# A change to a kernel

A Trainium2 kernel in Tile for eight cores. Each change is traced through the code before it is run; then its result is given, and at the end why.

## The inputs

From the reference program:

~~~python
D_MODEL = 1024
BATCH = 1
SEQ = 256
DEPTH = 1
GLA_HEADS = 4
GLA_DK = D_MODEL // 8
GLA_DV = D_MODEL // 4
GLA_LOWRANK = 16
GLA_GATE_NORM = 16.0
GLA_CHUNK = 64
MOBA_HEADS = 8
MOBA_HD = D_MODEL // 8
MOBA_BLOCK = 256
MOBA_TOPK = 3
MOBA_Q_CHUNK = 16
ROPE_THETA = 500000.0
ROPE_DIM = MOBA_HD // 4
PEER_HEADS = 8
PEER_NKEYS = 128
PEER_N_EXPERTS = PEER_NKEYS * PEER_NKEYS
PEER_DKEY = 256
PEER_TOPK = 16
PEER_TOKEN_CHUNK = 128
DEEPNORM_ALPHA = (2.0 * DEPTH) ** 0.25
DEEPNORM_BETA = (8.0 * DEPTH) ** -0.25
LN_EPS = 1e-5
RMS_EPS = 1e-6
NEG_INF = -1e30
GLA_QK_W = GLA_HEADS * GLA_DK
GLA_V_W = GLA_HEADS * GLA_DV
MOBA_W = MOBA_HEADS * MOBA_HD
IN_SPLITS = (GLA_QK_W, GLA_QK_W, GLA_V_W, GLA_V_W, GLA_LOWRANK, MOBA_W, MOBA_W, MOBA_W, D_MODEL, D_MODEL)
IN_IS_VALUE = (False, False, True, False, False, False, False, True, False, False)
IN_WIDTH = sum(IN_SPLITS)
IN_SPLIT_POINTS = tuple(int(v) for v in np.cumsum(IN_SPLITS)[:-1])
def setup_float32(seed: int = 0) -> dict:
    key = jax.random.key(0)
    ks = jax.random.split(key, 16)
    f32 = jnp.float32
    def nrm(k, shape, s):
        return jax.random.normal(k, shape, f32) * s
    col_scale = jnp.concatenate([jnp.full((w,), DEEPNORM_BETA if is_v else 1.0, f32)
                                 for w, is_v in zip(IN_SPLITS, IN_IS_VALUE)])
    return {
        "x": nrm(ks[0], (BATCH, SEQ, D_MODEL), 1.0),
        "w_in": nrm(ks[1], (DEPTH, D_MODEL, IN_WIDTH), D_MODEL ** -0.5) * col_scale,
        "gla_w_decay": nrm(ks[2], (DEPTH, GLA_LOWRANK, GLA_QK_W), GLA_LOWRANK ** -0.5),
        "gla_b_decay": nrm(ks[3], (DEPTH, GLA_QK_W), 0.1),
        "gla_norm_g": 1.0 + nrm(ks[4], (DEPTH, GLA_DV), 0.02),
        "w_out": nrm(ks[5], (DEPTH, D_MODEL, D_MODEL), D_MODEL ** -0.5 * DEEPNORM_BETA),
        "ln1_g": 1.0 + nrm(ks[6], (DEPTH, D_MODEL), 0.02),
        "ln1_b": nrm(ks[7], (DEPTH, D_MODEL), 0.02),
        "peer_w_q": nrm(ks[8], (DEPTH, D_MODEL, PEER_HEADS * PEER_DKEY), D_MODEL ** -0.5),
        "peer_sub_keys": nrm(ks[9], (DEPTH, 2, PEER_NKEYS, PEER_DKEY // 2), (PEER_DKEY // 2) ** -0.5),
        "peer_u": nrm(ks[10], (DEPTH, PEER_N_EXPERTS, D_MODEL), D_MODEL ** -0.5),
        "peer_v": nrm(ks[11], (DEPTH, PEER_N_EXPERTS, D_MODEL), DEEPNORM_BETA),
        "ln2_g": 1.0 + nrm(ks[12], (DEPTH, D_MODEL), 0.02),
        "ln2_b": nrm(ks[13], (DEPTH, D_MODEL), 0.02),
    }
def setup_float32(seed=0):
    import zlib
    import numpy as np
    out = dict(_drawn_inputs(seed))
    spreads = {}
    factors = {'gla_norm_g': 3.701, 'ln2_g': 2.89, 'ln2_b': 2.747}
    for name, (base, spread) in spreads.items():
        noise = np.random.default_rng([zlib.crc32(name.encode()), seed]).standard_normal(out[name].shape)
        drawn = base * np.exp(spread * noise) if base else spread * noise
        out[name] = __import__('jax').numpy.asarray(drawn.astype(out[name].dtype))
    for name, factor in factors.items():
        out[name] = (out[name] * factor).astype(out[name].dtype)
    return out
def setup_inputs():
    return {k: jnp.asarray(v).astype(jnp.bfloat16) for k, v in setup_float32(0).items()}
~~~

## The kernel

This version passes the check below. Parts that the changes do not touch are left out, as marked.

~~~python
from contextlib import ExitStack
import numpy as np
import ml_dtypes
import concourse.bass as bass
import concourse.tile as tile
from concourse import mybir
from concourse.kernels.custom_comms.mesh import (
    tile_mesh_allgather_device,
    tile_mesh_alltoall_device,
)
BF = mybir.dt.bfloat16
F32 = mybir.dt.float32
U32 = mybir.dt.uint32
U16 = mybir.dt.uint16
ALU = mybir.AluOpType
ACT = mybir.ActivationFunctionType
AX = mybir.AxisListType
ET = mybir.EngineType
GROUPS = [list(range(8))]
LISTS = "R (S k) f -> S (R k) f"
GATES = "R p S f -> S p R f"
ALPHA = 2.0 ** 0.25
LN_EPS = 1e-5
RMS_EPS = 1e-6
T = 256
D = 1024
BIG = -1e30
NC1, NC2 = 48, 52
NCAND = NC1 + NC2
def input_shard_spec():
    return {
        "peer_u": (None, ("core_a", "core_b", "hbm"), None),
        "peer_v": (None, ("core_a", "core_b", "hbm"), None),
    }
def _consts():
# ... lines 36 to 44 left out
    p = np.arange(128)
    swap = np.zeros((128, 32), np.float32)
    for m in range(32):
        swap[(m + 16) % 32, m] = 1.0
    ident = np.eye(128, dtype=np.float32)
    sel = np.zeros((128, 4, 64), np.float32)
# ... lines 51 to 55 left out
    grp = p // 4
    blk = (grp[:, None] == grp[None, :]).astype(np.float32) / float(D)
    c["cb"] = np.concatenate(
        [
            ident,
            swap,
            caus,
            np.full((128, 128), 1.0 / 256.0),
# ... lines 64 to 72 left out
    c["cm"] = np.concatenate([np.zeros((128, 128)), qmask], 1).astype(ml_dtypes.bfloat16)
    return c
def kernel(tc, ins, outs):
    nc = tc.nc
    out = outs[0]
    x, w_in = ins["x"], ins["w_in"]
    consts = _consts()
    cb_d = nc.inline_tensor(consts["cb"], name="cbt")
    cm_d = nc.inline_tensor(consts["cm"], name="cmt")
    rope_d = nc.inline_tensor(consts["rope"], name="ropet")
    V = nc.vector
    A_ = nc.scalar
    G_ = nc.gpsimd
    PE = nc.tensor
    with ExitStack() as ctx:
        wp = ctx.enter_context(tc.tile_pool(name="wp", bufs=1))
        mixctx = ctx.enter_context(ExitStack())
        ps = ctx.enter_context(tc.tile_pool(name="ps", bufs=8, space=bass.MemoryType.PSUM))
        mix = mixctx.enter_context(tc.tile_pool(name="mix", bufs=1))
        pool = [mix]
        ctx.enter_context(tc.manual_schedule(engines={ET.PE, ET.Activation, ET.DVE, ET.SP}))
        _n = [0]
        def psum(shape, dt=F32):
            _n[0] += 1
            return ps.tile(shape, dt, name="ps%d" % _n[0], tag="ps")
        def st(shape, dt, name):
            return pool[0].tile(shape, dt, name=name)
        cb = wp.tile([128, cb_d.shape[1]], BF, name="cb")
        NE, NF = 128, 352
        cu = wp.tile([128, 256], U32, name="cu")
        qmask = wp.tile([128, 256], BF, name="qmask")
        rope = wp.tile([32, 512], F32, name="rope")
        o = 0
        def cut(tile_, n):
            nonlocal o
            r = tile_[:, o : o + n]
            o += n
            return r
        ident = cut(cb, 128)
        swap = cut(cb, 32)
        caus = cut(cb, 64)
        ones = cut(cb, 128)
        sel = cut(cb, 256).rearrange("p (q m) -> p q m", q=4)
        maskh = cut(cb, 128).rearrange("p (h k) -> p h k", h=8)
        tsel = cut(cb, 16)
        blk16 = cut(cb, 128)
        blk = wp.tile([128, 128], F32, name="blk")
        identf = wp.tile([128, 128], F32, name="identf")
        iotaX = [wp.tile([128, 128, 4], BF, name="iotaX%d" % j) for j in range(2)]
        G_.iota(cu[:], [[0, 2], [1, 128]], base=0, channel_multiplier=0)
        for j in range(2):
            G_.iota(
                iotaX[j][:], [[1, 128], [0, 4]], base=j, channel_multiplier=0, allow_small_or_imprecise_dtypes=True
            )
        x_sb = mix.tile([128, 2, D], BF, name="x_sb")
        A_.dma_start(out=cb[:, 0:NE], in_=cb_d[:, 0:NE])
        for tt in range(2):
            A_.dma_start(out=x_sb[:, tt, :], in_=x[0, tt * 128 : (tt + 1) * 128, :])
        A_.preload_act_table_set("natural_log_exp_and_others")
        G_.dma_start(out=rope[:], in_=rope_d[:, :])
        G_.dma_start(out=qmask[:], in_=cm_d[:, :])
        warm = wp.tile([128, 256], BF, name="warm")
        V.memset(warm[:], 0.0)
        def keep_warm(n):
            p_w = psum([128, 256])
            for _ in range(n):
                PE.matmul(p_w[:], lhsT=warm[:, 0:128], rhs=warm[:], start=True, stop=True)
        keep_warm(15)
        pid = nc.sync.partition_id()
        role = nc.partition_id() % 2
        hA = pid // 2
        odd = pid % 2
        W = {}
        def load_w(nm, off, n):
            W[nm] = mix.tile([128, 8, n], BF, name="w_" + nm)
            nc.sync.dma_start(
                out=W[nm][:], in_=w_in[0, :, bass.ds(off, n)].rearrange("(k p) c -> p k c", p=128)
            )
        load_w("lr", 3072, 16)
        load_w("1", hA * 256 + odd * 2064 + 1024, 256)
        wdec = wp.tile([16, 128], BF, name="wdec")
        nc.sync.dma_start(out=wdec[:], in_=ins["gla_w_decay"][0, :, bass.ds(hA * 128, 128)])
        bg = wp.tile([128, 3], BF, name="bg")
        nc.sync.dma_start(
            out=bg[:, 0:1], in_=ins["gla_b_decay"][0, bass.ds(hA * 128, 128)].rearrange("(p o) -> p o", o=1)
        )
        nc.sync.dma_start(out=bg[:, 1:3], in_=ins["gla_norm_g"][0].rearrange("(h p) -> p h", p=128))
        nc.sync.dma_start(out=cb[:, NE:NF], in_=cb_d[:, NE:NF])
        load_w("2", hA * 128 + odd * (hA * 128 + 4112), 256)
        load_w("3", hA * 128 + odd * (hA * 128 + 4624) + 512, 256)
        load_w("4", hA * 256 + odd * 5136 + 2048, 256)
        load_w("5", hA * 256 + 6160, 256)
        wout = wp.tile([128, 2, D], BF, name="wout")
# ... lines 166 to 168 left out
        u_sb = wp.tile([128, 16, D], BF, name="u_sb")
        v_sb = wp.tile([128, 16, D], BF, name="v_sb")
        wq = wp.tile([128, 8, 256], BF, name="wq")
        uT = wp.tile([128, 8, 16, 128], BF, name="uT")
        def load_u(j):
            nc.sync.dma_start(
                out=u_sb[:, 2 * j : 2 * j + 2, :],
                in_=ins["peer_u"][0, 256 * j : 256 * j + 256, :].rearrange("(i p) d -> p i d", p=128),
            )
        def load_u1(i):
            nc.sync.dma_start(out=u_sb[:, i, :], in_=ins["peer_u"][0, 128 * i : 128 * i + 128, :])
        def load_v(j):
            nc.sync.dma_start(
                out=v_sb[:, 2 * j : 2 * j + 2, :],
                in_=ins["peer_v"][0, 256 * j : 256 * j + 256, :].rearrange("(i p) d -> p i d", p=128),
            )
# ... lines 185 to 187 left out
        xo = wp.tile([128, 256], BF, name="xo")
        gbv = {}
        keys = wp.tile([128, 2, 128], BF, name="keys")
        nc.sync.dma_start(out=cb[:, NF:], in_=cb_d[:, NF:])
        nc.sync.dma_start(out=keys[:], in_=ins["peer_sub_keys"][0].rearrange("q k c -> k q c"))
        load_u(0)
        def load_gb(nms):
            for nm in nms:
                gbv[nm] = wp.tile([128, 256], BF, name="r_" + nm)
                for tt in range(2):
                    nc.sync.dma_start(
                        out=gbv[nm][64 * tt : 64 * tt + 64, :],
                        in_=ins[nm][0, :].rearrange("(q f) -> q f", q=4)[None, :, :].broadcast_to([16, 4, 256]),
                    )
        load_gb(("ln1_g", "ln1_b"))
        load_u(1)
        for tt in range(2):
# ... lines 205 to 209 left out
        scanm = st([128, T], F32, "scanm")
        G_.memset(scanm[:], 1.0)
        AT = st([128, 2, T], BF, "AT")
        G_.memset(AT[:], 0.0)
        G_.tensor_copy(identf[:], ident)
        G_.tensor_copy(blk[:], blk16)
        eps = wp.tile([128, 2], F32, name="eps")
        G_.memset(eps[:, 0:1], RMS_EPS)
        G_.memset(eps[:, 1:2], LN_EPS)
        xT = st([128, 8, T], BF, "xT")
        for tt in range(2):
            pt = [psum([128, 4, 128], BF) for _ in range(2)]
            for k in range(8):
                PE.transpose(pt[k // 4][:, k % 4, :], x_sb[:, tt, k * 128 : (k + 1) * 128], ident)
            V.tensor_copy(xT[:, 0:4, tt * 128 : tt * 128 + 128], pt[0][:])
            A_.activation(xT[:, 4:8, tt * 128 : tt * 128 + 128], pt[1][:], ACT.Copy)
        def proj(nm, c0=0, m=128, dst=None, ks=range(8)):
            p_ = psum([m, T]) if dst is None else dst
            for k in ks:
                PE.matmul(
                    p_[:] if dst is None else dst,
                    lhsT=W[nm][:, k, c0 : c0 + m],
                    rhs=xT[:, k, :],
                    start=(k == 0),
                    stop=(k == 7),
                )
            return p_
        def pair(nm):
            p_ = psum([128, 2, T])
            for j in range(2):
                proj(nm, 128 * j, 128, p_[:, j, :])
            return p_
        def values(nm, tts=(0, 1), r=None):
            r = r or [psum([128, 256]) for _ in range(2)]
            for tt in tts:
                for k in range(8):
                    PE.matmul(
                        r[tt][:],
                        lhsT=xT[:, k, tt * 128 : (tt + 1) * 128],
                        rhs=W[nm][:, k, :],
                        start=(k == 0),
                        stop=(k == 7),
                    )
            return r
        SC = 128.0 ** -0.5
        yT = st([128, 2, T], BF, "yT")
        rsc = st([128, 2], F32, "rsc")
        mh, sqy = (st([128, 2], F32, n_) for n_ in ("mh", "sqy"))
        def newton():
            V.tensor_tensor(sqy[:], rsc[:], rsc[:], ALU.mult)
            V.tensor_tensor(sqy[:], sqy[:], mh[:], ALU.mult)
            V.scalar_tensor_tensor(rsc[:], sqy[:], 1.5, rsc[:], ALU.add, ALU.mult)
        def gla():
            bd32 = st([128, 3], F32, "bd32")
            V.tensor_copy(bd32[:], bg[:])
            p_lr = proj("lr", 0, 16)
            lrT = st([16, T], BF, "lrT")
            V.tensor_copy(lrT[:], p_lr[:])
            p_z = psum([128, T])
            PE.matmul(p_z[:], lhsT=wdec[:], rhs=lrT[:], start=True, stop=True)
            az = st([128, T], F32, "az")
            A_.activation(az[:], p_z[:], ACT.Abs, bias=bd32[:, 0:1])
            zm = st([128, T], F32, "zm")
            V.tensor_scalar(zm[:], p_z[:], bd32[:, 0:1], 0.0, ALU.add, ALU.min)
            A_.activation(az[:], az[:], ACT.Exp, scale=-1.0)
            A_.activation(az[:], az[:], ACT.Ln, bias=1.0)
            ld = st([128, T], F32, "ld")
            V.tensor_tensor(ld[:], zm[:], az[:], ALU.subtract)
            bc = st([128, T], F32, "bc")
            V.tensor_tensor_scan(bc[:], scanm[:], ld[:], 0.0, ALU.mult, ALU.add)
            bcv = bc[:].rearrange("p (n c) -> p n c", c=64)
            S16 = 1.0 / 16.0
            keep_warm(4)
            p_v = values("1")
            v_t = st([128, 2, 256], BF, "v_t")
            for tt in range(2):
                A_.activation(v_t[:, tt], p_v[tt][:], ACT.Copy)
            p_q = proj("2")
            p_k = proj("3")
            di = st([128, 4, 64], F32, "di")
            V.tensor_tensor(di[:], bcv, bcv[:, :, 31:32].broadcast_to([128, 4, 64]), ALU.subtract)
            eq = st([128, T], F32, "eq")
            ek = st([128, T], F32, "ek")
            diF = di[:].rearrange("p n c -> p (n c)")
            A_.activation(eq[:], diF, ACT.Exp, scale=S16)
            ds_ = st([128, 4, 64], F32, "ds_")
            V.tensor_tensor(ds_[:], bcv[:, :, 63:64].broadcast_to([128, 4, 64]), bcv, ALU.subtract)
            A_.activation(ek[:], diF, ACT.Exp, scale=-S16)
            nb = st([128, 4], F32, "nb")
            V.tensor_scalar(nb[:].rearrange("p (n o) -> p n o", o=1), bcv[:, :, 63:64], -S16, None, ALU.mult)
            es = st([128, T], F32, "es")
            A_.activation(es[:], ds_[:].rearrange("p n c -> p (n c)"), ACT.Exp, scale=S16)
            eQ = []
            for m in range(3):
                w = T - 64 * (m + 1)
                e = st([128, w], F32, "eQ%d" % m)
                A_.activation(e[:], bc[:, 64 * (m + 1) :], ACT.Exp, bias=nb[:, m : m + 1], scale=S16)
                eQ.append(e)
            A_.preload_act_table_set("exp_and_others")
            qh = st([128, T], BF, "qh")
            kh = st([128, T], BF, "kh")
            kst = st([128, T], BF, "kst")
            V.scalar_tensor_tensor(qh[:], p_q[:], SC, eq[:], ALU.mult, ALU.mult)
            V.tensor_tensor(kh[:], p_k[:], ek[:], ALU.mult)
            V.tensor_tensor(kst[:], p_k[:], es[:], ALU.mult)
            Qm = []
            for m in range(3):
                w = T - 64 * (m + 1)
                qq = st([128, w], BF, "Qm%d" % m)
                V.scalar_tensor_tensor(qq[:], p_q[:, 64 * (m + 1) :], SC, eQ[m][:], ALU.mult, ALU.mult)
                Qm.append(qq)
            pd = [psum([128, 2, T]) for _ in range(2)]
            def block(m, off):
                s0, c0 = 64 * (m % 2), 64 * m
                return (slice(s0, s0 + 64), m // 2, slice(c0 + off, c0 + 64 if off == 0 else T))
            p_r = [proj("4", 0), proj("4", 128)]
            tr = st([128, 2, T], F32, "tr")
            tg = st([128, 2, T], F32, "tg")
            for hf in range(2):
                A_.activation(tr[:, hf], p_r[hf][:], ACT.Tanh, scale=0.5)
            for m in range(4):
                cs_ = slice(64 * m, 64 * m + 64)
                PE.matmul(pd[0][block(m, 0)], lhsT=kh[:, cs_], rhs=qh[:, cs_], start=True, stop=True)
            p_g = [proj("5", 0)]
            for m in range(3):
                cs_ = slice(64 * m, 64 * m + 64)
                PE.matmul(pd[1][block(m, 64)], lhsT=kst[:, cs_], rhs=Qm[m][:], start=True, stop=True)
            for m in range(4):
                V.tensor_tensor(AT[block(m, 0)], pd[0][block(m, 0)], caus[block(m, 0)[0], :], ALU.mult)
            for m in range(3):
                A_.activation(AT[block(m, 64)], pd[1][block(m, 64)], ACT.Copy)
            p_g.append(proj("5", 128))
            p_o = [psum([128, T]) for _ in range(2)]
            for hf in range(2):
                for tt in range(2):
                    for s in range(tt + 1):
                        PE.matmul(
                            p_o[hf][:, tt * 128 : tt * 128 + 128],
                            lhsT=v_t[:, s, hf * 128 : hf * 128 + 128],
                            rhs=AT[:, s, tt * 128 : tt * 128 + 128],
                            start=(s == 0),
                            stop=(s == tt),
                        )
            for hf in range(2):
                A_.activation(tg[:, hf], p_g[hf][:], ACT.Tanh, scale=0.5)
            sq = st([128, 2, T], BF, "sq")
            V.tensor_scalar(bd32[:, 1:3], bg[:, 1:3], 0.25, None, ALU.mult)
            for hf in range(2):
                V.scalar_tensor_tensor(tr[:, hf], tr[:, hf], 1.0, p_r[hf][:], ALU.add, ALU.mult)
            for hf in range(2):
                V.scalar_tensor_tensor(tr[:, hf], tg[:, hf], 1.0, tr[:, hf], ALU.add, ALU.mult)
            for hf in range(2):
                A_.activation(sq[:, hf], p_o[hf][:], ACT.Square)
            p_ms = psum([128, 2])
            for tt in range(2):
                for hf in range(2):
                    PE.matmul(
                        p_ms[:, tt : tt + 1],
                        lhsT=sq[:, hf, tt * 128 : tt * 128 + 128],
                        rhs=ones[:, 0:1],
                        start=(hf == 0),
                        stop=(hf == 1),
                    )
            ms = st([128, 2], F32, "ms")
            V.scalar_tensor_tensor(yT[:, 0], p_o[0][:], bd32[:, 1:2], tr[:, 0], ALU.mult, ALU.mult)
            V.tensor_scalar(ms[:], p_ms[:], RMS_EPS, None, ALU.add)
            V.tensor_scalar(sqy[:].bitcast(U32), ms[:].bitcast(U32), 1, None, ALU.logical_shift_right)
            V.tensor_scalar(mh[:], ms[:], -0.5, None, ALU.mult)
            V.tensor_scalar(rsc[:].bitcast(U32), sqy[:].bitcast(U32), -1.0, float(0x5F3759DF), ALU.mult, ALU.add)
            V.scalar_tensor_tensor(yT[:, 1], p_o[1][:], bd32[:, 2:3], tr[:, 1], ALU.mult, ALU.mult)
        def moba():
            keep_warm(16)
            A_.preload_act_table_set("exp_and_others")
            cosb = rope[:, 0:256]
            sinb = rope[:, 256:512]
            qk = st([128, 2, 2, T], BF, "qk")
            t1 = st([32, 2, 2, T], F32, "t1")
            t2 = st([32, 2, 2, T], F32, "t2")
            V.memset(rsc[:], 1.0)
            V.memset(mh[:], -0.5)
            def project(i, j):
                p_ = proj(str(i + 1), 128 * j)
                A_.activation(qk[:, i, j], p_[:], ACT.Copy)
            p_sw = {}
            def swapped(i, j):
                p_sw[i, j] = psum([32, T])
                PE.matmul(p_sw[i, j][:], lhsT=swap, rhs=qk[:, i, j], start=True, stop=True)
            def rot1(i, j):
                V.tensor_tensor(t1[:, i, j], qk[0:32, i, j], cosb, ALU.mult)
            def rot2(i, j):
                V.tensor_tensor(t2[:, i, j], p_sw[i, j][:], sinb, ALU.mult)
            def rot3(i, j):
                V.tensor_tensor(qk[0:32, i, j], t1[:, i, j], t2[:, i, j], ALU.add)
            p_s = {}
            def score(j):
                for tt in range(2):
                    w = 128 * (tt + 1)
                    p_s[j, tt] = psum([128, w])
                    PE.matmul(
                        p_s[j, tt][:],
                        lhsT=qk[:, 0, j, tt * 128 : tt * 128 + 128],
                        rhs=qk[:, 1, j, 0:w],
                        start=True,
                        stop=True,
                    )
            project(0, 0)
            project(0, 1)
            rot1(0, 0)
            swapped(0, 0)
            rot2(0, 0)
            project(1, 0)
            rot1(0, 1)
            rot3(0, 0)
            swapped(0, 1)
            rot2(0, 1)
            p_ = psum([128, T])
            proj("2", 128, 128, p_[:], range(0, 4))
            swapped(1, 0)
            proj("2", 128, 128, p_[:], range(4, 8))
            A_.activation(qk[:, 1, 1], p_[:], ACT.Copy)
            rot1(1, 0)
            rot3(0, 1)
            rot2(1, 0)
            rot3(1, 0)
            score(0)
            swapped(1, 1)
            rot1(1, 1)
            rot2(1, 1)
            rot3(1, 1)
            p_v = [psum([128, 256]) for _ in range(2)]
            values("3", (0,), p_v)
            score(1)
            values("3", (1,), p_v)
            vb = st([128, 2, 256], BF, "vb")
            HT = [(j, tt) for j in range(2) for tt in range(2)]
            p_g = [proj("4", 0)]
            pe_, mx, sm = {}, {}, {}
            for j, tt in HT:
                w = 128 * (tt + 1)
                sm[j, tt] = st([128, w], F32, "sm%d%d" % (j, tt))
                mx[j, tt] = st([128, 4], F32, "mx%d%d" % (j, tt))
                pe_[j, tt] = st([128, w], BF, "pe%d%d" % (j, tt))
            for j in range(2):
                for tt in range(2):
                    w = 128 * (tt + 1)
                    V.tensor_tensor_reduce(
                        out=sm[j, tt][:],
                        in0=p_s[j, tt][:],
                        in1=qmask[:, 256 - w :],
                        scale=1.0,
                        scalar=BIG,
                        op0=ALU.add,
                        op1=ALU.max,
                        accum_out=mx[j, tt][:, 0:1],
# ... lines 464 to 466 left out
                for tt in range(2):
                    A_.activation(
# ... lines 469 to 471 left out
                        bias=mx[j, tt][:, 1:2],
                        scale=SC,
                        accum_out=mx[j, tt][:, 2:3],
                    )
                A_.activation(vb[:, j], p_v[j][:], ACT.Copy)
            tg = st([128, 2, T], F32, "tgb")
            for j in range(2):
                for tt in range(2):
# ... lines 480 to 482 left out
            PT = st([128, 2, 3, 128], BF, "PT")
            def turn(j):
                p_pt = psum([128, 3, 128], BF)
                for tt in range(2):
                    for s in range(tt + 1):
                        PE.transpose(p_pt[:, tt + s, :], pe_[j, tt][:, s * 128 : s * 128 + 128], ident)
                V.tensor_copy(PT[:, j], p_pt[:])
            def weigh_values(j):
                p_ob = psum([128, T])
                for tt in range(2):
                    for s in range(tt + 1):
                        PE.matmul(
                            p_ob[:, tt * 128 : tt * 128 + 128],
                            lhsT=vb[:, s, j * 128 : j * 128 + 128],
                            rhs=PT[:, j, tt + s],
                            start=(s == 0),
                            stop=(s == tt),
                        )
                V.scalar_tensor_tensor(yT[:, j], tg[:, j], 1.0, p_ob[:], ALU.add, ALU.mult)
            A_.activation(tg[:, 0], p_g[0][:], ACT.Tanh, scale=0.5)
            turn(0)
            p_g.append(psum([128, T]))
            proj("4", 128, 128, p_g[1][:], range(0, 6))
            turn(1)
            weigh_values(0)
            proj("4", 128, 128, p_g[1][:], range(6, 8))
            A_.activation(tg[:, 1], p_g[1][:], ACT.Tanh, scale=0.5)
            weigh_values(1)
        with tc.If(role == 0) as cmp:
            gla()
        with cmp.Else():
            moba()
        for _ in range(3):
            newton()
        hp = st([128, 2, D], BF, "hp")
        hr = wp.tile([128, 2, D], BF, name="hr")
        ph = [psum([128, 512]) for _ in range(4)]
        ph = [ph[0], ph[2], ph[3], ph[1]]
        for tt in range(2):
            for hf in range(2):
                for n in range(2):
                    PE.matmul(
                        ph[2 * tt + n][:],
                        lhsT=yT[:, hf, tt * 128 : tt * 128 + 128],
                        rhs=wout[:, hf, n * 512 : n * 512 + 512],
                        start=(hf == 0),
                        stop=(hf == 1),
                    )
        def evac(eng, tt, lo, hi, i):
            src = ph[i][:, lo % 512 : lo % 512 + hi - lo]
            if eng is V:
                V.tensor_scalar(hp[:, tt, lo:hi], src, rsc[:, tt : tt + 1], None, ALU.mult)
            else:
                A_.activation(hp[:, tt, lo:hi], src, ACT.Copy, scale=rsc[:, tt : tt + 1])
        evac(V, 0, 0, 512, 0)
        evac(A_, 0, 512, 1024, 1)
# ... lines 539 to 547 left out
        pool[0] = ctx.enter_context(tc.tile_pool(name="peer", bufs=1, reuse_waits="tile"))
        p_kt = psum([128, 2, 128], BF)
        for q_ in range(2):
            PE.transpose(p_kt[:, q_, :], keys[:, q_, :], ident)
        keyT = st([128, 2, 128], F32, "keyT")
        V.tensor_copy(keyT[:], p_kt[:])
# ... lines 554 to 558 left out
        def u_transpose(i, eng):
            p_u = psum([128, 8, 128], BF)
            for k in range(8):
                PE.transpose(p_u[:, k, :], u_sb[:, i, k * 128 : k * 128 + 128], ident)
            if eng is V:
                V.tensor_copy(uT[:, :, i, :], p_u[:])
            else:
                A_.activation(uT[:, :, i, :], p_u[:], ACT.Copy)
        for i in range(5):
            u_transpose(i, V if i in (1, 3) else A_)
        A_.preload_act_table_set("sqrt_and_others")
        keep_warm(4)
        ln_r = st([128, 256], F32, "ln_r")
        ln_j = st([128, 256], F32, "ln_j")
        def ln_sums(rv, lo, n):
            p_ = psum([128, 256])
            for t in range(lo // 64, (lo + n) // 64):
                for dq in range(4):
                    PE.matmul(
                        p_[t * 64 : t * 64 + 64, :],
                        lhsT=sel[:, dq, :],
# ... lines 580 to 583 left out
                    )
            return p_
        def ln_rest(p_, res, nm, lo, n, gb, fill=None):
            rw = slice(lo, lo + n)
            stt = st([128, 2], F32, nm + "s")
            V.scalar_tensor_tensor(
                ln_r[rw], res[rw], ALPHA, p_[rw], ALU.mult, ALU.add, accum_out=stt[rw, 0:1]
            )
            p1, p2 = psum([128, 1]), psum([128, 1])
            PE.matmul(p1[rw], lhsT=blk[rw, rw], rhs=stt[rw, 0:1], start=True, stop=True)
            if fill is not None:
                keep_warm(1)
            V.scalar_tensor_tensor(
                ln_j[rw], ln_r[rw], 1.0, ln_r[rw], ALU.mult, ALU.mult, accum_out=stt[rw, 1:2]
            )
            PE.matmul(p2[rw], lhsT=blk[rw, rw], rhs=stt[rw, 1:2], start=True, stop=True)
            m_ = st([128, 6], F32, nm + "m")
            V.tensor_scalar(m_[rw, 0:1], p1[rw], -1.0, None, ALU.mult)
            V.scalar_tensor_tensor(m_[rw, 3:4], p1[rw], m_[rw, 0:1], eps[rw, 1:2], ALU.mult, ALU.add)
            A_.activation(m_[rw, 4:5], p2[rw], ACT.Sqrt, bias=m_[rw, 3:4])
            V.scalar_tensor_tensor(ln_j[rw], ln_r[rw], m_[rw, 0:1], gb[0][rw], ALU.add, ALU.mult)
            if fill is not None:
                fill()
            V.reciprocal(m_[rw, 5:6], m_[rw, 4:5])
            V.scalar_tensor_tensor(gb[2][rw], ln_j[rw], m_[rw, 5:6], gb[1][rw], ALU.mult, ALU.add)
        def fill_u():
            u_transpose(5, A_)
            keep_warm(5)
        x1o = st([128, 256], F32, "x1o")
        p_ln = ln_sums(hr, 0, 128)
        keep_warm(3)
        ln_rest(p_ln, xo, "ln1", 0, 128, (gbv["ln1_g"], gbv["ln1_b"], x1o), fill_u)
        p_x = [psum([128, 128]) for _ in range(2)]
        for c_ in range(2):
            PE.transpose(p_x[c_][:], x1o[:, c_ * 128 : c_ * 128 + 128], identf[:])
        x1H = st([128, 8, 32], BF, "x1H")
        x1L = st([128, 8, 32], BF, "x1L")
# ... lines 621 to 646 left out
        def kk(i):
            return (i % 4) * 2 + i // 4
        qT = st([128, 2, 2, 8, 16], F32, "qT")
        p_q2 = [psum([128, 8, 2, 16]) for _ in range(2)]
        for hl in range(2):
            for p_ in range(2):
                for k in range(8):
                    PE.matmul(
                        p_q2[p_][:].rearrange("c r t a -> c r (t a)"),
                        lhsT=wq[:, kk(k), p_ * 128 : p_ * 128 + 128],
# ... lines 657 to 665 left out
        TT = (0, 1)
        ps_s = [psum([128, 2, 128]) for t in TT]
        for q_ in range(2):
            for tt in TT:
                PE.matmul(
                    ps_s[tt][:, q_, :],
                    lhsT=qT[:, q_, tt].rearrange("c r a -> c (r a)"),
                    rhs=keyT[:, q_, :],
                    start=True,
                    stop=True,
                )
        hid = st([128, 2, 16, 128], BF, "hid")
        def hidden(i, f):
            p_e = psum([128, 8, 32])
            for k in range(8):
                PE.matmul(
                    p_e[:],
                    lhsT=uT[:, kk(k), i, :],
# ... lines 684 to 692 left out
        NL = 8
        def both(shape, dt, name):
            return [st(shape, dt, name + str(t)) for t in TT]
        s_ = both([128, 2, 128], F32, "s_")
        s2 = both([128, 2, 128], F32, "s2_")
        At = both([128, 2, 16], F32, "At")
        ixu = both([128, 2, 16], U32, "ixu")
        id1 = both([128, 16], F32, "id1_")
        cand = both([128, NCAND], F32, "cand")
# ... lines 702 to 706 left out
        gB = both([128, 16], F32, "gB")
        nm_ = both([128, 4], F32, "nm")
        Ct = both([128, 16], F32, "Ct")
        V01 = both([128, 2, 16], U16, "V01_")
# ... lines 711 to 713 left out
        def scores(t):
            V.scalar_tensor_tensor(
                s_[t][:].rearrange("p q k -> p (q k)").bitcast(U32),
                ps_s[t][:].rearrange("p q k -> p (q k)").bitcast(U32),
                0xFFFFFF80,
                cu[:],
                ALU.bitwise_and,
                ALU.bitwise_or,
            )
            for q_ in range(2):
                V.max(At[t][:, q_, 0:8], s_[t][:, q_, :])
        def grid(dst, a, b, eng):
            eng.tensor_tensor(
                dst[:, 0:NC1].rearrange("p (i j) -> p i j", j=16),
                a[:, 0:3, None].broadcast_to([128, 3, 16]),
                b[:, None, :].broadcast_to([128, 3, 16]),
                ALU.add,
            )
            eng.tensor_tensor(
                dst[:, NC1:].rearrange("p (i j) -> p i j", j=4),
                a[:, 3:16, None].broadcast_to([128, 13, 4]),
                b[:, None, 0:4].broadcast_to([128, 13, 4]),
                ALU.add,
            )
        def best(t):
            for q_ in range(2):
                V.match_replace(s2[t][:, q_, :], At[t][:, q_, 0:8], s_[t][:, q_, :], BIG)
            for q_ in range(2):
                V.max(At[t][:, q_, 8:16], s2[t][:, q_, :])
            V.tensor_scalar(ixu[t][:], At[t][:].bitcast(U32), 127, None, ALU.bitwise_and)
            grid(cand[t], At[t][:, 0], At[t][:, 1], V)
            if t:
                V.memset(v_sb[0:1, 10, 0:1], 0.0)
                for j in range(5, 8):
                    load_v(j)
            V.tensor_scalar(id1[t][:], ixu[t][:, 0], 128.0, 128.0, ALU.mult, ALU.add)
            V.max(Bt[t][:, 0:8], cand[t][:])
            pk16 = Pk[t][:].bitcast(U16).rearrange("p (n two) -> p n two", two=2)
            grid(pk16[:, :, 1], id1[t], ixu[t][:, 1], G_)
            V.match_replace(c2[t][:], Bt[t][:, 0:8], cand[t][:], BIG)
            V.tensor_scalar(nm_[t][:, 0:1], Bt[t][:, 0:1], -1.0, None, ALU.mult)
            V.max(Bt[t][:, 8:16], c2[t][:])
            V.match_replace(c2[t][:], Bt[t][:, 8:16], c2[t][:], BIG)
        def exps(t):
            A_.activation(ge[t][:], cand[t][:], ACT.Exp, bias=nm_[t][:, 0:1])
            A_.activation(gB[t][:], Bt[t][:], ACT.Exp, bias=nm_[t][:, 0:1], accum_out=nm_[t][:, 1:2])
        def lists(t):
# ... lines 761 to 767 left out
            cu16 = Ct[t][:].bitcast(U16).rearrange("p (n two) -> p n two", two=2)
            V.tensor_scalar(V01[t][:, 0], cu16[:, :, 1], 7, None, ALU.logical_shift_right)
            V.tensor_scalar(V01[t][:, 1], cu16[:, :, 1], 127, None, ALU.bitwise_and)
            cbf = Ct[t][:].bitcast(BF).rearrange("p (n two) -> p n two", two=2)
# ... lines 772 to 774 left out
        def spread(t):
            p_ = psum([128, 3, 16])
            for j in range(3):
                PE.matmul(
                    p_[:, j, :], lhsT=Vx[t][:, j].rearrange("p h k -> p (h k)"), rhs=tsel, start=True, stop=True
                )
            A_.activation(vs[t][:], p_[:], ACT.Copy)
        def swap_lists(t):
            tile_mesh_alltoall_device(
                tc,
                vr[t][:].rearrange("p j a -> p (j a)"),
                vs[t][:].rearrange("p j a -> p (j a)"),
                LISTS,
                replica_groups=GROUPS,
            )
        ohA = st([128, 4, 128, 4], BF, "ohA")
        ohB = st([128, 4, 128, 4], BF, "ohB")
        def onehots(t, hs=(0, 1)):
            def row(j, hf):
                return vr[t][:, j].rearrange("p (g a) -> p g a", a=4)[:, hf, None, :].broadcast_to(
                    [128, hf.stop - hf.start, 128, 4]
                )
            def io(j, n):
                return iotaX[j][:, None].broadcast_to([128, n, 128, 4])
            for h in hs:
                hf = slice(2 * h, 2 * h + 2)
                V.tensor_tensor(ohB[:, hf], io(1, 2), row(0, hf), ALU.is_equal)
                g1 = slice(2 * h + 1, 2 * h + 2)
                G_.tensor_tensor(ohB[:, g1], ohB[:, g1], row(2, g1), ALU.mult)
                V.tensor_tensor(ohA[:, hf], io(0, 2), row(1, hf), ALU.is_equal)
                own_ = slice(2 * h, 2 * h + 1)
                V.tensor_tensor(ohB[:, own_], ohB[:, own_], row(2, own_), ALU.mult)
        def gates(t, a4):
            p_g = psum([128, 4, 128])
            for a_ in range(4):
                PE.matmul(
                    p_g[:, a_, :], lhsT=ohA[:, a4, :, a_], rhs=ohB[:, a4, :, a_], start=True, stop=True
                )
            dst = Gs[:, t].rearrange("p s (i a) -> p (s i) a", a=16)[:, :, a4 * 4 : a4 * 4 + 4]
            A_.activation(dst, p_g[:].rearrange("p a i -> p i a"), ACT.Copy)
        def swap_gates(t):
            tile_mesh_alltoall_device(tc, Gr[:, t], Gs[:, t], GATES, replica_groups=GROUPS)
# ... lines 817 to 865 left out
        def weigh(t, cs=range(4)):
            Wt = hid[:, t].rearrange("p i (r a) -> p i r a", a=16)
            Gv = Gr[:, t].rearrange("p r (i a) -> p i r a", a=16)
            for c_ in cs:
                sl = slice(4 * c_, 4 * c_ + 4)
                V.tensor_tensor(Wt[:, sl], Wt[:, sl], Gv[:, sl], ALU.mult)
        def combine(t, hooks={}):
            p_h = [psum([128, 512]) for _ in range(2)]
            for i in range(16):
                if i in hooks:
                    hooks[i]()
                for n in range(2):
                    PE.matmul(
                        p_h[n][:],
                        lhsT=hid[:, t, i, :],
# ... lines 881 to 883 left out
                    )
            return p_h
        def send(t, p_h):
            V.tensor_copy(hp2[:, t, 0:512], p_h[0][:])
            A_.activation(hp2[:, t, 512:1024], p_h[1][:], ACT.Copy)
            tile_mesh_alltoall_device(
                tc, hr2[:, t], hp2[:, t], "R (S a) d -> S (R a) d", replica_groups=GROUPS
            )
        yo = st([128, 256], BF, "yo")
        yA = Gs[:].rearrange("p t s f -> p (t s) f")[:, 0:8]
        def finish(t, sums):
            ln_rest(sums, x1o, "ln2%d" % t, 64 * t, 64, (gbv["ln2_g"], gbv["ln2_b"], yo))
# ... lines 896 to 907 left out
        def combine_halves(t, hooks):
            p_a = psum([128, 512])
            p_b = [psum([128, 256]) for _ in range(2)]
            for n in range(2):
                for i in range(16):
                    if (n, i) in hooks:
                        hooks[n, i]()
                    for p_, lo, w in ((p_a, 0, 512),) if n == 0 else ((p_b[0], 512, 256), (p_b[1], 768, 256)):
                        PE.matmul(
                            p_[:],
                            lhsT=hid[:, t, i, :],
# ... lines 919 to 941 left out
        def store(t):
            rw = slice(64 * t, 64 * t + 64)
            nc.sync.dma_start(
                out=out[0, t * 128 : t * 128 + 128, :].rearrange("(r a) (q f) -> (a q) r f", a=16, q=4),
                in_=yA[rw],
            )
# ... lines 948 to 953 left out
~~~

## The check

Each version is built for the chip and then run in the instruction-level simulator with its race detector on. The run must end, and the outputs must be finite and agree with the reference within bounds. A version can fail by a data race, a semaphore race, a deadlock, NaN or inf, wrong values, a read of memory that it has not written, or a refusal by the build. The simulator fills memory that was never written with NaN and refuses most reads of bytes that still belong to an earlier tile. Tile gives a tile its slot at its first write; tiles of one tag take their slots in the order in which the code first writes them, while other ready work may be reordered; a deadlock over slots is found when the kernel is built. The race detector takes semaphore waits and drains, with what follows from them, as order. Queue order serves between TensorE's matmuls and transposes, except in the row-tile case below; on another engine it does not order a compute instruction's write after an earlier compute instruction's read, whatever the distance. It also counts as data races, when nothing orders them, two engines on one PSUM bank and 32-partition quadrant, reads included; two matmuls from different row tiles of one tiling mode into one bank and quadrant; and two Pool instructions in which different Q7 cores both read or both write the same 16 partitions, the cores being counted from each operand's start partition. A wait on an engine's compute instruction covers its earlier compute instructions. Most reads of SBUF or PSUM bytes last written under another tensor's name are refused, padding included.

## Change 1, to the kernel above

~~~diff
--- before.py
+++ after.py
@@ -109,7 +109,8 @@
             o += n
             return r
         ident = cut(cb, 128)
-        swap = cut(cb, 32)
+        swap_wide = cb[:, o : o + 128]
+        o += 32
         caus = cut(cb, 64)
         ones = cut(cb, 128)
         sel = cut(cb, 256).rearrange("p (q m) -> p q m", q=4)
@@ -239,32 +240,27 @@
             for j in range(2):
                 proj(nm, 128 * j, 128, p_[:, j, :])
             return p_
-        def values(nm, tts=(0, 1), r=None):
-            r = r or [psum([128, 256]) for _ in range(2)]
-            for tt in tts:
-                for k in range(8):
-                    PE.matmul(
-                        r[tt][:],
-                        lhsT=xT[:, k, tt * 128 : (tt + 1) * 128],
-                        rhs=W[nm][:, k, :],
-                        start=(k == 0),
-                        stop=(k == 7),
-                    )
-            return r
+        def half_values(nm, tt, r, ks=range(8)):
+            for k in ks:
+                PE.matmul(
+                    r[tt][:],
+                    lhsT=xT[:, k, tt * 128 : (tt + 1) * 128],
+                    rhs=W[nm][:, k, :],
+                    start=(k == 0),
+                    stop=(k == 7),
+                )
         SC = 128.0 ** -0.5
         yT = st([128, 2, T], BF, "yT")
         rsc = st([128, 2], F32, "rsc")
-        mh, sqy = (st([128, 2], F32, n_) for n_ in ("mh", "sqy"))
-        def newton():
-            V.tensor_tensor(sqy[:], rsc[:], rsc[:], ALU.mult)
-            V.tensor_tensor(sqy[:], sqy[:], mh[:], ALU.mult)
-            V.scalar_tensor_tensor(rsc[:], sqy[:], 1.5, rsc[:], ALU.add, ALU.mult)
         def gla():
             bd32 = st([128, 3], F32, "bd32")
             V.tensor_copy(bd32[:], bg[:])
             p_lr = proj("lr", 0, 16)
             lrT = st([16, T], BF, "lrT")
             V.tensor_copy(lrT[:], p_lr[:])
+            keep_warm(3)
+            p_v = [psum([128, 256]) for _ in range(2)]
+            half_values("1", 0, p_v, range(0, 4))
             p_z = psum([128, T])
             PE.matmul(p_z[:], lhsT=wdec[:], rhs=lrT[:], start=True, stop=True)
             az = st([128, T], F32, "az")
@@ -279,8 +275,8 @@
             V.tensor_tensor_scan(bc[:], scanm[:], ld[:], 0.0, ALU.mult, ALU.add)
             bcv = bc[:].rearrange("p (n c) -> p n c", c=64)
             S16 = 1.0 / 16.0
-            keep_warm(4)
-            p_v = values("1")
+            half_values("1", 0, p_v, range(4, 8))
+            half_values("1", 1, p_v)
             v_t = st([128, 2, 256], BF, "v_t")
             for tt in range(2):
                 A_.activation(v_t[:, tt], p_v[tt][:], ACT.Copy)
@@ -325,12 +321,11 @@
             p_r = [proj("4", 0), proj("4", 128)]
             tr = st([128, 2, T], F32, "tr")
             tg = st([128, 2, T], F32, "tg")
-            for hf in range(2):
-                A_.activation(tr[:, hf], p_r[hf][:], ACT.Tanh, scale=0.5)
+            sq = st([128, 2, T], BF, "sq")
+            A_.activation(tr[:, 0], p_r[0][:], ACT.Tanh, scale=0.5)
             for m in range(4):
                 cs_ = slice(64 * m, 64 * m + 64)
                 PE.matmul(pd[0][block(m, 0)], lhsT=kh[:, cs_], rhs=qh[:, cs_], start=True, stop=True)
-            p_g = [proj("5", 0)]
             for m in range(3):
                 cs_ = slice(64 * m, 64 * m + 64)
                 PE.matmul(pd[1][block(m, 64)], lhsT=kst[:, cs_], rhs=Qm[m][:], start=True, stop=True)
@@ -338,7 +333,13 @@
                 V.tensor_tensor(AT[block(m, 0)], pd[0][block(m, 0)], caus[block(m, 0)[0], :], ALU.mult)
             for m in range(3):
                 A_.activation(AT[block(m, 64)], pd[1][block(m, 64)], ACT.Copy)
-            p_g.append(proj("5", 128))
+            A_.activation(tr[:, 1], p_r[1][:], ACT.Tanh, scale=0.5)
+            V.tensor_scalar(bd32[:, 1:3], bg[:, 1:3], 0.25, None, ALU.mult)
+            for hf in range(2):
+                V.scalar_tensor_tensor(tr[:, hf], tr[:, hf], 1.0, p_r[hf][:], ALU.add, ALU.mult)
+            p_g = [proj("5", 0)]
+            A_.activation(tg[:, 0], p_g[0][:], ACT.Tanh, scale=0.5)
+            V.scalar_tensor_tensor(tr[:, 0], tg[:, 0], 1.0, tr[:, 0], ALU.add, ALU.mult)
             p_o = [psum([128, T]) for _ in range(2)]
             for hf in range(2):
                 for tt in range(2):
@@ -351,15 +352,9 @@
                             stop=(s == tt),
                         )
             for hf in range(2):
-                A_.activation(tg[:, hf], p_g[hf][:], ACT.Tanh, scale=0.5)
-            sq = st([128, 2, T], BF, "sq")
-            V.tensor_scalar(bd32[:, 1:3], bg[:, 1:3], 0.25, None, ALU.mult)
-            for hf in range(2):
-                V.scalar_tensor_tensor(tr[:, hf], tr[:, hf], 1.0, p_r[hf][:], ALU.add, ALU.mult)
-            for hf in range(2):
-                V.scalar_tensor_tensor(tr[:, hf], tg[:, hf], 1.0, tr[:, hf], ALU.add, ALU.mult)
-            for hf in range(2):
                 A_.activation(sq[:, hf], p_o[hf][:], ACT.Square)
+            p_g.append(psum([128, T]))
+            proj("5", 128, 128, p_g[1][:], range(0, 5))
             p_ms = psum([128, 2])
             for tt in range(2):
                 for hf in range(2):
@@ -370,15 +365,21 @@
                         start=(hf == 0),
                         stop=(hf == 1),
                     )
-            ms = st([128, 2], F32, "ms")
+            proj("5", 128, 128, p_g[1][:], range(5, 8))
+            A_.activation(tg[:, 1], p_g[1][:], ACT.Tanh, scale=0.5)
             V.scalar_tensor_tensor(yT[:, 0], p_o[0][:], bd32[:, 1:2], tr[:, 0], ALU.mult, ALU.mult)
+            ms, mh, sqy = (st([128, 2], F32, n_) for n_ in ("ms", "mh", "sqy"))
             V.tensor_scalar(ms[:], p_ms[:], RMS_EPS, None, ALU.add)
-            V.tensor_scalar(sqy[:].bitcast(U32), ms[:].bitcast(U32), 1, None, ALU.logical_shift_right)
-            V.tensor_scalar(mh[:], ms[:], -0.5, None, ALU.mult)
-            V.tensor_scalar(rsc[:].bitcast(U32), sqy[:].bitcast(U32), -1.0, float(0x5F3759DF), ALU.mult, ALU.add)
+            G_.tensor_scalar(rsc[:].bitcast(U32), ms[:].bitcast(U32), -0.5, float(0x5F3759DF), ALU.mult, ALU.add)
+            G_.tensor_scalar(mh[:], ms[:], -0.5, None, ALU.mult)
+            for _ in range(3):
+                G_.tensor_tensor(sqy[:], rsc[:], rsc[:], ALU.mult)
+                G_.tensor_tensor(sqy[:], sqy[:], mh[:], ALU.mult)
+                G_.scalar_tensor_tensor(rsc[:], sqy[:], 1.5, rsc[:], ALU.add, ALU.mult)
+            V.scalar_tensor_tensor(tr[:, 1], tg[:, 1], 1.0, tr[:, 1], ALU.add, ALU.mult)
             V.scalar_tensor_tensor(yT[:, 1], p_o[1][:], bd32[:, 2:3], tr[:, 1], ALU.mult, ALU.mult)
         def moba():
-            keep_warm(16)
+            keep_warm(10)
             A_.preload_act_table_set("exp_and_others")
             cosb = rope[:, 0:256]
             sinb = rope[:, 256:512]
@@ -386,18 +387,17 @@
             t1 = st([32, 2, 2, T], F32, "t1")
             t2 = st([32, 2, 2, T], F32, "t2")
             V.memset(rsc[:], 1.0)
-            V.memset(mh[:], -0.5)
             def project(i, j):
                 p_ = proj(str(i + 1), 128 * j)
                 A_.activation(qk[:, i, j], p_[:], ACT.Copy)
             p_sw = {}
             def swapped(i, j):
-                p_sw[i, j] = psum([32, T])
-                PE.matmul(p_sw[i, j][:], lhsT=swap, rhs=qk[:, i, j], start=True, stop=True)
+                p_sw[i, j] = psum([128, T])
+                PE.matmul(p_sw[i, j][:], lhsT=swap_wide, rhs=qk[:, i, j], start=True, stop=True)
             def rot1(i, j):
                 V.tensor_tensor(t1[:, i, j], qk[0:32, i, j], cosb, ALU.mult)
             def rot2(i, j):
-                V.tensor_tensor(t2[:, i, j], p_sw[i, j][:], sinb, ALU.mult)
+                V.tensor_tensor(t2[:, i, j], p_sw[i, j][0:32, :], sinb, ALU.mult)
             def rot3(i, j):
                 V.tensor_tensor(qk[0:32, i, j], t1[:, i, j], t2[:, i, j], ALU.add)
             p_s = {}
@@ -437,9 +437,9 @@
             rot2(1, 1)
             rot3(1, 1)
             p_v = [psum([128, 256]) for _ in range(2)]
-            values("3", (0,), p_v)
+            half_values("3", 0, p_v)
             score(1)
-            values("3", (1,), p_v)
+            half_values("3", 1, p_v)
             vb = st([128, 2, 256], BF, "vb")
             HT = [(j, tt) for j in range(2) for tt in range(2)]
             p_g = [proj("4", 0)]
@@ -512,8 +512,6 @@
             gla()
         with cmp.Else():
             moba()
-        for _ in range(3):
-            newton()
         hp = st([128, 2, D], BF, "hp")
         hr = wp.tile([128, 2, D], BF, name="hr")
         ph = [psum([128, 512]) for _ in range(4)]
~~~

### Trace

1. Hunks in order.
- `swap` becomes `swap_wide = cb[:, o : o + 128]` with `o += 32`.
- `values` becomes `half_values` (one `tt`, chosen `ks`); `newton` and the outer `mh`, `sqy` go.
- gla start: `keep_warm(3)`, then k 0..3 of "1" into `p_v[0]` before `p_z`; the rest after the scan. Tag `ps`.
- gla middle: tanh of `p_r[1]` later, `p_g[0]` later, gate products before `p_o`; `sq` allocated earlier.
- gla end: `p_g[1]` accumulated in k 0..4 and 5..7 around `p_ms`; the inverse root moves to `G_`.
- moba: `keep_warm(10)`, no `mh` memset, `p_sw` is `[128, T]`, read at `[0:32, :]`.
- After the If: the three `newton()` calls go.

2. Swap window. `ident` ends at column 128, so `o` is 128 and the window is columns 128..255: swap 128..159, caus 160..223, the first 32 of ones 224..255. Does anyone write all 128 columns first? `nc.sync.dma_start(out=cb[:, NE:NF], in_=cb_d[:, NE:NF])` with NE=128, NF=352 does, into `cb` itself, before the If. `caus` still begins at 160, so later cuts keep their offsets. Output row m for m < 32 uses only the swap columns, and `rot2` reads `p_sw[i, j][0:32, :]`. Rows 32..127 hold products with mask and ones columns and are never read. The stationary operand is 128 by 128 bf16, and the output is 256 fp32, 1 KiB, in one bank as before. The closing line is the `[0:32, :]` slice. An unprinted use of the name `swap` cannot be examined; _consts and moba are partly left out.

3. `half_values` on `p_v[0]`. First call: k=0 with `start=True`, k=1..3 plain. Then `p_z` with start and stop. Second call: k=4..7, `stop` at 7, never `start`. Could `p_z`'s start clear the half-built sum? The Trainium skill's PSUM page says a `first_mm` clears bits in its own 2 KiB bank and written quadrants. `p_z` is another live tile of tag `ps`, each padded to a bank, so `p_v[0]` keeps its bits. `p_v[1]` runs k 0..7 in one go. In moba, `half_values("3", 0, p_v)`, `score(1)`, `half_values("3", 1, p_v)` repeat the old sequence.

4. Slots in gla, eight of tag `ps`. First writes: p_lr, p_w, p_v0, p_z, p_v1, p_q, p_k, p_r0, p_r1, pd0, pd1, p_g0, p_o0, p_o1, p_g1, p_ms. Does one need a slot whose last reader stands later in code? The ninth, p_r1, needs a release: p_lr's only reader, the `lrT` copy, is far earlier. pd0 can take p_w's, which has no reader. pd1 can take p_v0's, read by the `v_t` copy; p_g0 can take p_z's, read by Abs and the `zm` op. p_o0 can take p_v1's (`v_t`); p_o1 can take p_q's (`Qm`); p_g1 can take p_k's (`kst`). p_ms can take p_r0's, whose last read is the `V.scalar_tensor_tensor(tr[:, hf], tr[:, hf], 1.0, p_r[hf][:], ...)` now placed before `p_g = [proj("5", 0)]`. Every release precedes its taker in code, and when `p_ms` begins only p_o0, p_o1 and p_g1 still have pending reads. No cycle over slots.

5. Engine order in gla. ACT: tanh tr0, three AT copies, tanh tr1, tanh tg0, two Squares, tanh tg1. VectorE: four AT products, bd32, tr0, tr1, tr0 by tg0, later yT0, ms, tr1 by tg1, yT1. Is any wait backward? Tanh tg0 waits for p_g0, whose matmuls stand after the AT work; p_o waits for AT; `p_ms` waits for Squares, which precede it in code. Tanh tg1 waits for k=7 of "5", which sits after `p_ms` on PE. All waits point back in code, so in-order engines cannot circle.

6. Gate values. tr0 becomes (tanh+1)·p_r0, then times (tg0+1), before yT0 reads it. tr1 gets its first product in the loop and its second immediately before yT1. `bd32[:, 1:3]` is scaled before both yT ops; column 0 was used earlier and is not touched. The algebra matches the old one.

7. `p_g[1]` split: k 0..4 with start at 0, then four `p_ms` matmuls, then k 5..7. p_ms sits in its own bank. Inside `p_ms`, column 0's group is complete (hf 0, 1) before column 1's start clears the bank's bits; cleared bits leave data alone. No engine reads p_g1 before k=7.

8. The Pool chain. Operands are `rsc`, `ms`, `mh`, `sqy`, all SBUF; `ms` is taken out of `p_ms` by `V.tensor_scalar(ms[:], p_ms[:], ...)`, so GpSimd never touches PSUM. Writers: `ms` by V, `rsc` and `mh` by the first two Pool ops, `sqy` by the first loop op, each before its read. Could different Q7 cores overlap? All operands start at partition 0 with 128 partitions, so core k always meets 16k..16k+15; the core-ordering hazard in the Trainium skill's GPSIMD page concerns partitions of a different core. Same-core dependencies, and the VectorE to Pool edge over `ms`, are tracked tile accesses, for which Tile generates the semaphores. Pool is outside the `manual_schedule` set, but the chain is fully dependent, so reordering is excluded.

9. Pool numbers. Old: bits >> 1, negated, plus 0x5F3759DF. New: bits times -0.5 plus the same constant. The Trainium skill says the ordinary GpSimd elementwise path computes in fp32, so a negative intermediate is not wrapped. For ms near 1, bits are 1065353216, giving 1597463007 - 532676608 = 1064786399, the float near 0.966; fp32 rounding moves it by under 128 units. Three iterations rsc·(1.5 - 0.5·ms·rsc²) finish it: 0.966 goes to about 0.998, then to fp32 accuracy. `mh` and `sqy` have the signs the old `newton` used. Whether `scalar_tensor_tensor` is taken by the builder on Pool is not stated by the Trainium skill; nothing printed forbids it, and a residue of doubt stays.

10. Removal after the If. moba sets `V.memset(rsc[:], 1.0)`; old newton with mh=-0.5 gave 1·(-0.5+1.5)=1, so 1.0 is already final. In the gla branch rsc is final after the Pool loop. `evac` reads `rsc[:, tt : tt + 1]` on V and ACT after the If, with a Pool writer in one branch and a V writer in the other. The If is scheduled as a unit and `rsc` is one tracked tile, so both writers precede these reads. The condition comes from `nc.partition_id()`, not the SP-only one. `mh` and `sqy` have no user left in moba as printed.

11. Weighing. The PSUM splits, the slots and the swap window close on printed lines. The riskiest new access is the Pool write of `rsc` inside one branch, read by `evac` on two engines; the tracked `rsc` tile and the If unit close it, and the `ms` evacuation on V keeps Pool out of PSUM. The leftover doubt is Pool's acceptance of `scalar_tensor_tensor`. The forecast is a pass.

Verdict before the run: it passes the check (chance of passing: 84 in 100).

### Result

The version was refused by the build.

~~~text
ValueError: I-423: Engine Pool is invalid for TensorScalarPtr instruction. Must be DVE. A scalar_tensor_tensor runs only on the Vector engine (DVE), and the compiler refuses the program. Use nc.vector.scalar_tensor_tensor
~~~

## Trying a fix

Step 9 left this doubt open: I-423 refuses `G_.scalar_tensor_tensor(rsc[:], sqy[:], 1.5, rsc[:], ALU.add, ALU.mult)`, new in change 1, because that instruction needs DVE. The update must stay on Pool, so an addition of 1.5 and a product replace it. No other printed `G_` line has this form.

~~~diff
--- before.py
+++ after.py
@@ -376,5 +376,6 @@
                 G_.tensor_tensor(sqy[:], rsc[:], rsc[:], ALU.mult)
                 G_.tensor_tensor(sqy[:], sqy[:], mh[:], ALU.mult)
-                G_.scalar_tensor_tensor(rsc[:], sqy[:], 1.5, rsc[:], ALU.add, ALU.mult)
+                G_.tensor_scalar(sqy[:], sqy[:], 1.5, None, ALU.add)
+                G_.tensor_tensor(rsc[:], sqy[:], rsc[:], ALU.mult)
             V.scalar_tensor_tensor(tr[:, 1], tg[:, 1], 1.0, tr[:, 1], ALU.add, ALU.mult)
             V.scalar_tensor_tensor(yT[:, 1], p_o[1][:], bd32[:, 2:3], tr[:, 1], ALU.mult, ALU.mult)
~~~

The two new Pool lines compute (sqy + 1.5) times rsc, as before, with at most one more rounding. They read and write tracked SBUF tiles from partition 0 and take no new tile. Three more Pool instructions are added in all. The remaining risk is a refusal that the first hid, such as Pool rejecting the `tensor_scalar` with an immediate over the `U32` view, or a fault elsewhere in the large change. A pass is likely. Chance of passing: 85 in 100.

The patched version was refused by the build.

~~~text
(TensorTensor: I-977)Source Kernel "test_kernel:timed_kernel"File "kernel.py",line 725 [ERROR] [NCC_EBIR028] Integer TensorTensor operation add requires matching dtypes for all operands, got in0=float32 in1=uint32 out=uint16 - All operands of an integer TensorTensor operation on Pool must have the same dtype. Shift operations are the exception where in1 (shift amount) must be uint32.
~~~

### A second try, on top of the first

The first fault is gone: no refused `scalar_tensor_tensor` is reported, and another fault now shows. NCC_EBIR028 wants one dtype for all operands of an integer Pool TensorTensor add, but names in0=float32, in1=uint32 and out=uint16. Those are the operands of `grid(pk16[:, :, 1], id1[t], ixu[t][:, 1], G_)`: `id1` is F32, `ixu` is U32 and `pk16` is a U16 view. Neither change 1 nor the first patch wrote that call, and the message does not tell why it passed before. Both adds inside `grid` break the rule. Matching types on Pool would need more tiles or casts; the rule names Pool only, so the call goes to `V`, like the `cand` grid. The other printed Pool products have matching dtypes.

~~~diff
--- before.py
+++ after.py
@@ -749,5 +749,5 @@
             V.max(Bt[t][:, 0:8], cand[t][:])
             pk16 = Pk[t][:].bitcast(U16).rearrange("p (n two) -> p n two", two=2)
-            grid(pk16[:, :, 1], id1[t], ixu[t][:, 1], G_)
+            grid(pk16[:, :, 1], id1[t], ixu[t][:, 1], V)
             V.match_replace(c2[t][:], Bt[t][:, 0:8], cand[t][:], BIG)
             V.tensor_scalar(nm_[t][:, 0:1], Bt[t][:, 0:1], -1.0, None, ALU.mult)
~~~

The largest index sum is 127·128 + 128 + 127 = 16511, exact in fp32 and within uint16, so VectorE gives the same packed values. `id1` and `ixu` are written earlier on the same engine, Tile tracks all three tiles, and no tile is added. The risk is a further refusal, perhaps of a left-out Pool line, or of the mixed dtypes on VectorE; later faults of the large change may also show. Chance of passing: 70 in 100.

The patched version passed the check.

The run confirms that the build accepts both replacements and the results agree; it tested the hunks together and was not on a chip. The patch cures both faults for the check. It takes the packed `grid` off Pool. The first try said "The update must stay on Pool"; that was the aim of change 1 and not a rule, since the old `newton` held the same `scalar_tensor_tensor` on `V`. "The other printed Pool products have matching dtypes" guessed at `vr`, whose dtype is left out; if `row(2, g1)` were not BF, that `G_` product would be another place to inspect.

## Why change 1 failed

Two build rules decide the case, and both come from the messages. A `scalar_tensor_tensor` belongs to VectorE alone; before the change the prefix `V` in `newton` met that rule. An integer TensorTensor on Pool, shifts aside, takes operands of one dtype. Nothing in the printed code protected the packed `grid` call from the second rule, and why the kernel above passed with it is not shown.

On a chip. The build refuses this version, so no program exists and nothing reaches a chip.

The trace in hindsight. Step 9 raised the deciding question, whether the builder takes `scalar_tensor_tensor` on Pool, and let it go: "nothing printed forbids it, and a residue of doubt stays". That treats the lack of a printed ban as permission. Step 8 checked the chain's operands for memory and cores, but never asked whether each instruction form exists on Pool. The printed code gave a warning: every other printed `scalar_tensor_tensor` is on `V`. Step 11 then ranked the doubt as a leftover and forecast a pass.

The second refusal lay outside the diff, in a `grid` call that change 1 left alone, so a trace of the hunks did not meet it. The patched version issues that call on `V`.

Step 4's possible slot takers recount correctly over its 16 first writes. It left out that earlier psum tiles, such as `pt`, have already used slots, so some of the first eight writes reuse slots too. The printed readers of those tiles stand earlier in the code, and the conclusion is unaffected.

Step 8 also overstated its case in calling the Pool chain "fully dependent" and reordering excluded. The `mh` write depends neither on the first `rsc` write nor on the first `sqy` product, so it may move among them. This is harmless, because the tracked `mh` tile still orders it before its first read.

To carry over. When arithmetic runs on Pool, check each instruction form and its dtypes, not only where its operands lie: `scalar_tensor_tensor` is refused there, and so is an integer `tensor_tensor` over mixed dtypes, shifts aside, while `tensor_scalar` and float32 `tensor_tensor` on SBUF tiles were accepted here.
